# A change to a kernel

A Trainium2 kernel in raw Bass. Each change is traced through the code before it is run; then its result is given, and at the end why.

## The inputs

From the reference program:

~~~python
D_MODEL = 1024
BATCH = 1
SEQ = 256
DEPTH = 1
DEC_BATCH = 8
DEC_SEQ = 1
PAST_LEN = 1024
PAGE_SIZE = 128
N_HEADS = 16
N_KV_HEADS = 2
HEAD_DIM = 64
GROUP = N_HEADS // N_KV_HEADS
WINDOW = 128
ATTN_W = N_HEADS * HEAD_DIM
KV_W = N_KV_HEADS * HEAD_DIM
D_RNN = 1280
N_RNN_BLOCKS = 10
RNN_BLOCK = D_RNN // N_RNN_BLOCKS
CONV_W = 4
LRU_C = 8.0
N_EXPERTS = 32
TOP_K = 4
D_FF = 1024
SWIGLU_LIMIT = 7.0
SWIGLU_ALPHA = 1.702
MOE_BLOCK = 128
LN_EPS = 1e-5
DEEPNORM_ALPHA = (2 * DEPTH) ** 0.25
DEEPNORM_BETA = (8 * DEPTH) ** -0.25
PROJ_SPLITS = [ATTN_W, KV_W, KV_W, D_RNN, D_RNN, D_MODEL, D_MODEL]
PROJ_W = sum(PROJ_SPLITS)
kernel_name = "hybrid_swa_rglru_moe_deepnorm_step"
~~~

The reference program's inputs, by name, type and shape:

~~~text
x_prompt: float32 [1, 256, 1024]
x_sample: float32 [8, 1, 1024]
cache_k: float32 [1, 8, 128, 2, 64]
cache_v: float32 [1, 8, 128, 2, 64]
state_conv: float32 [1, 8, 3, 1280]
state_h: float32 [1, 8, 1280]
w_in: float32 [1, 1024, 5888]
attn_sinks: float32 [1, 16]
conv_w: float32 [1, 4, 1280]
conv_b: float32 [1, 1280]
rg_wa: float32 [1, 10, 128, 128]
rg_ba: float32 [1, 1280]
rg_wx: float32 [1, 10, 128, 128]
rg_bx: float32 [1, 1280]
rg_lambda: float32 [1, 1280]
w_attn_out: float32 [1, 1024, 1024]
w_rnn_out: float32 [1, 1280, 1024]
w_out: float32 [1, 1024, 1024]
ln1_g: float32 [1, 1024]
ln1_b: float32 [1, 1024]
w_router: float32 [1, 1024, 32]
b_router: float32 [1, 32]
w_up: float32 [1, 32, 1024, 2048]
b_up: float32 [1, 32, 2048]
w_down: float32 [1, 32, 1024, 1024]
b_down: float32 [1, 32, 1024]
ln2_g: float32 [1, 1024]
ln2_b: float32 [1, 1024]
~~~

## The kernel

This version passes the check below. Parts that the changes do not touch are left out, as marked.

~~~python
from contextlib import ExitStack
import numpy as np
import concourse.bass as bass
from concourse import mybir
F32 = mybir.dt.float32
F32R = mybir.dt.float32r
I32 = mybir.dt.int32
ALU = mybir.AluOpType
ACT = mybir.ActivationFunctionType
AX = mybir.AxisListType
P = 128
D = 1024
SEQ, DECB = 256, 8
T = SEQ + DECB
KD = D // P
TILES = [(0, 128), (128, 128), (256, 8)]
NH, NKV, HD = 16, 2, 64
# ... lines 18 to 20 left out
DR = 1280
RT = DR // P
CONV = 4
NE, TOPK, DFF = 32, 4, 1024
FT = 2 * DFF // P
LIMIT, SALPHA = 7.0, 1.702
ALPHA = 2.0 ** 0.25
EPS = 1e-5
PROJ = D + 2 * KVW + 2 * DR + 2 * D
CAP = 64
# ... lines 31 to 37 left out
RING = 6
SLOT = 2048
# ... lines 40 to 44 left out
C_ID, C_STACK, C_TRI, C_IOTA, C_DIST = 0, 128, 192, 320, 448
# ... lines 46 to 49 left out
C_W = C_EIDX + 1
# ... lines 51 to 58 left out
    for blk in range(2):
# ... lines 60 to 70 left out
def plan():
# ... lines 72 to 75 left out
    chunks, tiles = [], []
# ... lines 77 to 85 left out
    for name, what in (("r", "wa"), ("i", "wx")):
        chunks.append((what, 0))
# ... lines 88 to 104 stand in the diff
    chunks += [("wout", 2 * i) for i in range(4)] + [("ln1", 0), ("bup", 0)]
    return chunks, tiles, order, n_tiles_chunks
def build(nc, a):
    chunks, tiles, order, NPC = plan()
# ... lines 109 to 114 stand in the diff
    with ExitStack() as whole:
        def sb(name, shape, dt=F32, scope=whole):
            return scope.enter_context(nc.sbuf_tensor(name, shape, dt))
        def sem(name):
            return whole.enter_context(nc.semaphore(name))
        bank = [whole.enter_context(nc.psum_tensor(f"bank{i}", [P, 512], F32)) for i in range(8)]
        const = sb("const", [P, C_W])
        ident = const[:, C_ID:C_ID + P]
        stack = const[:, C_STACK:C_STACK + CAP]
        iota = const[:, C_IOTA:C_IOTA + P]
        raw = sb("raw", [P, RING, SLOT])
        xtok = sb("xtok", [P, 3, D])
# ... lines 127 to 133 left out
        stats = sb("stats", [P, 3, 12])
        mv = sb("mv", [P, 3, 2])
        sd = sb("sd", [P, 3])
        rstd = sb("rstd", [P, 3])
        warm = sb("warm", [P, 1])
        epsc = sb("epsc", [P, 1])
        early = ExitStack()
        xT = sb("xT", [P, KD, T], scope=early)
        first = ExitStack()
        parr = sb("parr", [80, P], scope=first)
        statr = sb("statr", [32, DR], scope=first)
# ... lines 145 to 149 left out
        stat = sb("stat", [P, RT, 32], scope=early)
        sink = sb("sink", [P, NH], scope=early)
        sinkc = sb("sinkc", [NH, 1], scope=early)
        wr = sb("wr", [P, KD, NE], scope=early)
        brb = sb("brb", [P, NE], scope=early)
# ... lines 155 to 165 left out
        otok = sb("otok", [P, 2, D], scope=early)
        oT = qT
        kc = sb("kc", [P, DECB, KVW], scope=early)
        vc = sb("vc", [P, DECB, KVW], scope=early)
        xrp = sb("xrp", [P, RT, T], scope=early)
        xrs = sb("xrs", [P, RT, DECB], scope=early)
        xc = sb("xc", [P, RT, T], scope=early)
        yr = sb("yr", [P, RT, T], scope=early)
        rg = sb("rg", [P, RT, T], scope=early)
        ig = sb("ig", [P, RT, T], scope=early)
        ga = sb("ga", [P, KD, T], scope=early)
        gb = sb("gb", [P, KD, T], scope=early)
        sg = sb("sg", [P, RT, T], scope=early)
        den = xrp
        hrec = xc
        sgf = sg[:, :, :].rearrange("p a b -> p (a b)")
        kcT = sgf[:, 0:1024].rearrange("p (b k) -> p b k", b=DECB)
        slog = sgf[0:NH, 1024:2048].rearrange("p (b k) -> p b k", b=DECB)
        qz = sgf[:, 2048:2176].rearrange("p (b h) -> p b h", b=DECB)
        pTs = sgf[:, 2176:2304].rearrange("p (b h) -> p b h", b=DECB)
# ... lines 186 to 192 stand in the diff
        rsm = rgf[:, 888:900].rearrange("p (i t) -> p i t", i=4)
        posmT = rgf[0:NE, 900:900 + T]
# ... lines 195 to 206 left out
        xh = sb("xh", [P, 3, D], F32R, scope=late)
        xl = sb("xl", [P, 3, D], F32R, scope=late)
        ysb = sb("ysb", [P, D], scope=late)
        gt = sb("gt", [P, T], scope=late)
        onehot = sb("onehot", [P, 3, 3 * CAP], F32R, scope=late)
# ... lines 212 to 216 left out
        yT = sb("yT", [P, KD, T], scope=late)
        late.close()
        s_const = sem("s_const")
        s_x = sem("s_x")
        s_par = sem("s_par")
# ... lines 222 to 224 left out
        s_bd = sem("s_bd")
# ... lines 226 to 229 left out
        x_turned = sem("x_turned")
        xT_ready = sem("xT_ready")
        par_turned = sem("par_turned")
        par_ready = sem("par_ready")
        tile_done = sem("tile_done")
        tile_evac = sem("tile_evac")
# ... lines 236 to 248 left out
        o_norm = sem("o_norm")
        o_turned = sem("o_turned")
        oT_ready = sem("oT_ready")
        conv_ready = sem("conv_ready")
        lam_in = sem("lam_in")
        lam_exp = sem("lam_exp")
        lam_ready = sem("lam_ready")
        gates_done = sem("gates_done")
        tanh_done = sem("tanh_done")
        ratio_ready = sem("ratio_ready")
        root_done = sem("root_done")
        decay_done = sem("decay_done")
        gelu_done = sem("gelu_done")
        y_rnn_ready = sem("y_rnn_ready")
        s_kt = sem("s_kt")
        s_kte = sem("s_kte")
        s_qz = sem("s_qz")
# ... lines 266 to 272 left out
        s_os = sem("s_os")
# ... lines 274 to 276 left out
        mix_done = sem("mix_done")
        pack_ready = sem("pack_ready")
        pack_turned = sem("pack_turned")
        rows_ready = sem("rows_ready")
        var_ready = sem("var_ready")
        sd_ready = sem("sd_ready")
        x1_ready = sem("x1_ready")
        x1_turned = sem("x1_turned")
        x1T_ready = sem("x1T_ready")
        logits_done = sem("logits_done")
# ... lines 287 to 306 left out
        xh_ready = sem("xh_ready")
        xl_ready = sem("xl_ready")
# ... lines 309 to 323 left out
        y_cleared = sem("y_cleared")
        final_done = sem("final_done")
        var2_ready = sem("var2_ready")
        sd2_ready = sem("sd2_ready")
        ln2_loaded = sem("ln2_loaded")
        fin_ready = sem("fin_ready")
        def slot(c):
            return raw[:, c % RING, :]
# ... lines 332 to 334 left out
        def chunk_ready(e, c):
            e.wait_ge(loaded[c % RING], 16 * loads(c))
        def low_ready(e, i, b):
            if i in ON_POOL:
# ... lines 339 to 344 stand in the diff
        block = whole.enter_context(nc.Block())
        @block.sync
        def _(sp):
# ... lines 348 to 353 left out
            def used(c):
                if c < NPC:
                    sp.wait_ge(tile_done, max(n for n in range(NT1) if tiles[n][2] == c) + 1)
                elif c < CH_RO:
                    sp.wait_ge(out_done, 2 * (c - CH_AO) + 2)
# ... lines 359 to 369 stand in the diff
                if kind == "win":
                    pieces = [(slot(c).rearrange("p (k n) -> p k n", k=KD), win[:, :, at0:at0 + 256])]
# ... lines 372 to 427 left out
        def _(pool):
# ... lines 429 to 448 left out
            with pool.Fori(0, blocks) as b:
                for i in ON_POOL:
                    pool.wait_ge(hi_ready, b * 12 + (i + 1))
                    pool.tensor_tensor(lo[:, i % SPLITS, :], slot(NCH + i), hi[:, i % SPLITS, :].bitcast(F32),
# ... lines 453 to 462 stand in the diff
                    else a[name][0].rearrange("(t p) -> t p", p=P)
                n = 40 if name == "conv_w" else RT
                act.dma_start(parr[r0:r0 + n, :], src).then_inc(s_par, 16)
                r0 += n
            act.dma_start(statr[0:24, :], a["state_conv"][0].rearrange("b j c -> (b j) c")).then_inc(s_par, 16)
            act.dma_start(statr[24:32, :], a["state_h"][0]).then_inc(s_par, 16)
# ... lines 469 to 472 left out
            act.dma_start(vc[0:P - 1, :, :], a["cache_v"][0, :, 1:WIN].rearrange("b w g d -> w b (g d)"))\
# ... lines 474 to 492 stand in the diff
                    last = act.activation(lg[:, h % 2, blk, :], lg[:, h % 2, blk, :], ACT.Exp,
                                          bias=negm[:, blk, h:h + 1], accum_out=rsum[:, blk, h:h + 1])
                last.then_inc(probs_ready, 1)
            for what, n in order:
                if what == "tile":
                    name, idx, _, _ = tiles[n]
# ... lines 499 to 507 left out
                    elif name in ("r", "i"):
# ... lines 509 to 511 left out
                        ins = act.activation((rg if name == "r" else ig)[:, idx, :], ps, ACT.Identity,
                                             bias=par[:, col:col + 1])
                    else:
# ... lines 515 to 520 stand in the diff
                    act.activation(ktok[:, :], bank[6][:, 256:384], ACT.Copy).then_inc(kv_ready, 1)
                    act.activation(kv8[:, :, :], bank[7][0:DECB, 0:256].rearrange("p (b n) -> p b n", b=2), ACT.Copy)\
                        .then_inc(kv_ready, 1)
                elif what == "step":
                    h = n - 1
                    if 0 <= h < NH:
# ... lines 527 to 529 left out
                        act.activation(pT[:, h % 2, :], bank[6][:, 0:384], ACT.Copy).then_inc(pT_ready, 1)
                    h = n - 2
                    if 0 <= h < NH:
                        act.wait_ge(pv_done, h + 1)
                        act.activation(otok[:, :, h * HD:(h + 1) * HD],
                                       bank[7][:, (h % 4) * P:(h % 4 + 1) * P].rearrange("p (b n) -> p b n", b=2),
                                       ACT.Copy).then_inc(o_ready, 1)
                    if n < NH:
                        exps(n)
# ... lines 539 to 544 stand in the diff
                            act.wait_ge(s_kt, j + 1)
# ... lines 546 to 548 left out
                    elif n == 1:
                        act.wait_ge(s_sm, 1)
                        act.activation(slog, slog, ACT.Exp).then_inc(s_ex, 1)
                        act.activation(srow[:, 1, :], srow[:, 1, :], ACT.Exp).then_inc(s_ex, 1)
                    elif n == 2:
# ... lines 554 to 599 stand in the diff
                    ins = act.activation(gx[:, h * 512:(h + 1) * 512], bank[6 + h][:, :], ACT.Copy)
# ... lines 601 to 616 left out
            with act.Fori(0, blocks) as b:
# ... lines 618 to 654 left out
                sigmoid(3)
# ... lines 656 to 683 stand in the diff
                if h == 0:
                    pe.wait_ge(kz_ready, 1)
                    pe.wait_ge(tile_evac, 10)
# ... lines 687 to 712 left out
            for what, n in order:
                if what == "tile":
# ... lines 715 to 718 left out
                    if n >= 4:
                        pe.wait_ge(tile_evac, n - 3)
                    if name in ("r", "i"):
                        pe.wait_ge(conv_ready, idx + 1 if name == "r" else RT)
                        last = pe.matmul(bank[n % 4][:, 0:T], slot(c)[:, idx * P:(idx + 1) * P], xc[:, idx, :],
                                         start=True, stop=True)
                    else:
                        w = slot(c).rearrange("p (k n) -> p k n", k=KD)
                        for k in range(KD):
# ... lines 728 to 733 stand in the diff
                    for blk in range(2):
                        pe.transpose(bank[6][:, blk * P:(blk + 1) * P], vT[:, blk * P:(blk + 1) * P], ident)
                    pe.transpose(bank[6][:, 256:384], kT[:, P:2 * P], ident)
                    pe.transpose(bank[7][0:DECB, 0:P], kT[:, SEQ:T], ident)
                    pe.transpose(bank[7][0:DECB, P:2 * P], vT[:, SEQ:T], ident).then_inc(kv_turned, 1)
                elif what == "step":
# ... lines 740 to 743 left out
                    if 0 <= n - 1 < NH:
# ... lines 745 to 750 stand in the diff
                        pe.wait_ge(scores_taken, NH)
# ... lines 752 to 755 left out
                    elif n == 1:
                        pe.wait_ge(s_kte, 2)
                        pe.wait_ge(s_qz, 1)
                        pe.wait_ge(o_ready, NH)
# ... lines 760 to 768 left out
                    else:
                        pe.wait_ge(s_pte, 1)
                        for b in range(DECB):
# ... lines 772 to 785 stand in the diff
                    pe.wait_ge(tile_evac, NT1)
                else:
                    pe.wait_ge(out_evac, m - 3)
                if m < 8:
                    c, half = CH_AO + m // 2, m % 2
                    w, src, kk = slot(c).rearrange("p (k n) -> p k n", k=KD), oT, KD
                else:
                    c, half = CH_RO + m - 8, 0
                    w, src, kk = slot(c)[:, 0:DR].rearrange("p (k n) -> p k n", k=RT), yr, RT
                    pe.wait_ge(y_rnn_ready, 1)
# ... lines 796 to 800 left out
            pe.wait_ge(pack_ready, 1)
            pe.wait_ge(oT_ready, 4)
            for g, (n0, n1) in enumerate(((0, 4), (4, 8), (8, 10))):
# ... lines 804 to 831 stand in the diff
                for u in range(t):
# ... lines 833 to 886 left out
            pe.wait_ge(xh_ready, 3)
            pe.wait_ge(xl_ready, 3)
            gather(0)
            gather(1)
# ... lines 891 to 897 stand in the diff
                    if j >= 2 and half == 0:
# ... lines 899 to 980 left out
        def _(dve):
            steps = [0]
            def link(ins):
                steps[0] += 1
                ins.then_inc(v, 1)
                dve.wait_ge(v, steps[0])
# ... lines 987 to 1033 left out
            def conv(n):
# ... lines 1035 to 1041 left out
                for j in range(1, CONV):
# ... lines 1043 to 1045 left out
                    ins = dve.scalar_tensor_tensor(out=os_, in0=src, scalar=w(j), in1=os_, op0=ALU.mult, op1=ALU.add)
                    if j < CONV - 1:
# ... lines 1048 to 1053 stand in the diff
                    if n < RT:
                        conv(n)
                elif what == "sample" and n == 0:
# ... lines 1057 to 1061 left out
                    last.then_inc(s_qz, 1)
# ... lines 1063 to 1082 left out
                elif what == "sample" and n == 3:
                    dve.wait_ge(s_pv, 1)
                    ps = bank[5][:, 0:P].rearrange("p (b h) -> p b h", b=DECB)
                    for g in range(2):
                        for q in range(2):
# ... lines 1088 to 1093 stand in the diff
                    dve.tensor_tensor(esk[:, :, :], negm[:, :, :],
                                      sink[:, :].unsqueeze(1).broadcast_to([P, 2, NH]), ALU.add).then_inc(den_in, 1)
# ... lines 1096 to 1098 left out
                    dve.wait_ge(o_ready, NH)
                    for blk in range(2):
# ... lines 1101 to 1125 stand in the diff
                ps = bank[m % 4][:, 0:T]
                if m < 8:
                    dve.tensor_tensor(ga[:, m, :], ga[:, m, :], ps, ALU.mult).then_inc(out_evac, 1)
                else:
                    f = m - 8
# ... lines 1131 to 1159 stand in the diff
                link(dve.max(m8[0:n, t, :], l))
                dve.tensor_scalar(rsm[0:n, 0, t:t + 1], m8[0:n, t, 0:1], -1.0, None, ALU.mult).then_inc(top_ready, 1)
                dve.tensor_scalar(R(1, t, n), l, v4, None, ALU.is_equal)
                link(dve.tensor_scalar(R(0, t, n), l, v4, None, ALU.is_gt))
                link(dve.tensor_reduce(rsm[0:n, 1, t:t + 1], R(0, t, n), AX.X, ALU.add))
                link(dve.tensor_scalar(rsm[0:n, 1, t:t + 1], rsm[0:n, 1, t:t + 1], -1.0, float(TOPK),
                                       ALU.mult, ALU.add))
                link(dve.tensor_tensor_scan(R(2, t, n), ones[0:n, 0:NE], R(1, t, n), 0.0, ALU.mult, ALU.add))
# ... lines 1168 to 1173 stand in the diff
                link(dve.tensor_tensor(R(5, t, n), R(5, t, n), R(4, t, n), ALU.mult))
                link(dve.tensor_reduce(rsm[0:n, 2, t:t + 1], R(5, t, n), AX.X, ALU.add))
# ... lines 1176 to 1202 left out
            dve.memset(negj[:, 0:NE], 0.0)
# ... lines 1204 to 1209 stand in the diff
            dve.wait_ge(table_done, 1)
# ... lines 1211 to 1213 left out
            for half in range(2):
                dst = bup[:, :, :].rearrange("p (j h f) n -> p j h f n", j=NG, h=2)[:, :, half, :, :]
                dve.tensor_scalar(dst, bank[5 + half][:, 0:8 * NB].rearrange("p (j f n) -> p j f n", j=NG, f=2),
# ... lines 1217 to 1228 stand in the diff
                ins.then_inc(done, 1)
            def gates(col, done):
# ... lines 1231 to 1233 left out
                ins.then_inc(done, 1)
            def add(d, count):
# ... lines 1236 to 1238 left out
            one_hot(bass.ds(1, 1), onehot_ready)
# ... lines 1240 to 1249 stand in the diff
                    inner[0] += 1
                    ins.then_inc(vm, 1)
                    dve.wait_ge(vm, b * CHAIN + inner[0])
                def split(i):
                    dve.wait_ge(hi_ready, b * 12 + (i + 1))
                    dve.tensor_tensor(lo[:, i % SPLITS, :], slot(NCH + i), hi[:, i % SPLITS, :].bitcast(F32),
                                      ALU.subtract).then_inc(lo_ready, 1)
# ... lines 1257 to 1307 left out
            dve.wait_ge(gated_turned, blocks + 1)
# ... lines 1309 to 1318 stand in the diff
OUTS = [("o_yp", (1, SEQ, D)), ("o_ys", (DECB, 1, D)), ("o_kp", (1, 1, WIN, NKV, HD)), ("o_vp", (1, 1, WIN, NKV, HD)),
# ... lines 1320 to 1335 left out
~~~

## The check

Each version is built for the chip and then run in the instruction-level simulator with its race detector on. The run must end, and the outputs must be finite and agree with the reference within bounds. A version can fail by a data race, a semaphore race, a deadlock, NaN or inf, wrong values, a read of memory that it has not written, or a refusal by the build. The simulator fills memory that was never written with NaN and refuses most reads of bytes that still belong to an earlier tile.

## Change 1, to the kernel above

~~~diff
--- before.py
+++ after.py
@@ -88,17 +88,19 @@
         tiles.extend((name, n, len(chunks) - 1, 0) for n in range(RT))
     section("ga", off_ga, D)
     section("gb", off_gb, D)
+    placed = {("yr", 8): ("sample", 0), ("yr", 9): ("sample", 1), ("i", 9): ("sample", 2), ("ga", 0): ("sample", 3),
+              ("ga", 1): ("gate", 0), ("ga", 3): ("oturn", 0), ("ga", 5): ("gate", 1)}
     order = []
     step = 0
     for n, (name, idx, _, _) in enumerate(tiles):
         order.append(("tile", n))
-        if n == 3:
-            order.append(("kvturn", 0))
-        if name == "yr" or (name in ("ga", "gb") and step < NH + 2):
+        if n in (3, 5):
+            order.append(("parturn", 0) if n == 3 else ("kvturn", 0))
+        if name in ("xr", "yr") and step < NH + 2:
             order.append(("step", step))
             step += 1
-        if name == "gb" and idx in (2, 3, 5, 7):
-            order.append(("sample", (2, 3, 5, 7).index(idx)))
+        if (name, idx) in placed:
+            order.append(placed[name, idx])
     assert step == NH + 2
     n_tiles_chunks = len(chunks)
     chunks += [("wao", 256 * i) for i in range(4)] + [("wro", P * i) for i in range(8)]
@@ -109,6 +111,7 @@
     NCH = len(chunks)
     CH_AO, CH_RO, CH_OUT, CH_LN, CH_BUP = NPC, NPC + 4, NPC + 12, NPC + 16, NPC + 17
     NT1 = len(tiles)
+    N_GATES = max(n for n in range(NT1) if tiles[n][0] == "i") + 1
     def flat(name):
         ap = a[name]
         return ap[0]
@@ -186,7 +189,7 @@
         srow = sb("srow", [NH, 4, DECB], scope=early)
         pack = sb("pack", [P, RT, 20], scope=early)
         lamt = sb("lamt", [P, 8, RT], scope=early)
-        rgf = rg[:, :, :].rearrange("p a b -> p (a b)")
+        rgf = sgf[:, 1024:RT * T]
         rt = rgf[:, 0:768].rearrange("p (i t e) -> p i t e", i=8, t=3)
         lgt = rgf[:, 768:864].rearrange("p (t e) -> p t e", t=3)
         m8 = rgf[:, 864:888].rearrange("p (t e) -> p t e", t=3)
@@ -339,6 +342,7 @@
                 e.wait_ge(lo_pool_ready, b * len(ON_POOL) + (ON_POOL.index(i) + 1))
             else:
                 e.wait_ge(lo_ready, b * len(ON_DVE) + (ON_DVE.index(i) + 1))
+        TURN_TO = (0, 1, 6, 7, 0)
         CBANK = (6, 7)
         LOADED0 = [16 * loads(NCH + i) for i in range(12)]
         PER_BLOCK = [16 * (loads(NCH + i + 12) - loads(NCH + i)) for i in range(12)]
@@ -359,11 +363,15 @@
                 elif c < CH_OUT:
                     sp.wait_ge(out_done, 8 + c - CH_RO + 1)
                 elif c < CH_LN:
-                    sp.wait_ge(mix_done, c - CH_OUT + 1)
+                    sp.wait_ge(mix_done, 3)
                 elif c == CH_LN:
                     sp.wait_ge(x1_ready, 3)
                 else:
                     sp.wait_ge(table_done, 1)
+            sp.dma_start(const[:, :], a["consts"]).then_inc(s_const, 16)
+            for t in range(2):
+                sp.dma_start(xtok[:, t, :], a["x_prompt"][0, t * P:(t + 1) * P, :]).then_inc(s_x, 16)
+            sp.dma_start(xtok[0:DECB, 2, :], a["x_sample"][:, 0, :]).then_inc(s_x, 16)
             for c, (kind, at0) in enumerate(chunks):
                 if c >= RING:
                     used(c - RING)
@@ -453,10 +461,6 @@
                                        ALU.subtract).then_inc(lo_pool_ready, 1)
         @block.scalar
         def _(act):
-            act.dma_start(const[:, :], a["consts"]).then_inc(s_const, 16)
-            for t in range(2):
-                act.dma_start(xtok[:, t, :], a["x_prompt"][0, t * P:(t + 1) * P, :]).then_inc(s_x, 16)
-            act.dma_start(xtok[0:DECB, 2, :], a["x_sample"][:, 0, :]).then_inc(s_x, 16)
             r0 = 0
             for name in ("conv_w", "conv_b", "rg_ba", "rg_bx", "rg_lambda"):
                 src = a[name][0].rearrange("j (t p) -> (j t) p", p=P) if name == "conv_w" \
@@ -474,19 +478,17 @@
                 .then_inc(s_cache, 16)
             act.dma_start(wr[:, :, :], flat("w_router").rearrange("(k p) e -> p k e", p=P)).then_inc(s_bd, 16)
             act.dma_start(brb[:, :], a["b_router"].partition_broadcast(P)).then_inc(s_bd, 16)
-            def turned_x(ready, done):
-                for g in range(5):
-                    act.wait_ge(ready, g + 1)
-                    if g < 4:
-                        t, d0 = g // 2, 4 * (g % 2)
-                        act.activation(xT[:, d0:d0 + 4, t * P:(t + 1) * P],
-                                       bank[g][:, :].rearrange("p (d n) -> p d n", d=4), ACT.Copy).then_inc(done, 1)
-                    else:
-                        act.activation(xT[:, :, SEQ:T], bank[4][:, 0:64].rearrange("p (d n) -> p d n", d=KD),
-                                       ACT.Copy).then_inc(done, 1)
-            turned_x(x_turned, xT_ready)
-            act.wait_ge(lam_in, 1)
-            act.activation(lamt[:, 2, :], lamt[:, 1, :], ACT.Exp, scale=-1.0).then_inc(lam_exp, 1)
+            def turned_x(g, frm, ready, done):
+                act.wait_ge(ready, g + 1)
+                if g < 4:
+                    t, d0 = g // 2, 4 * (g % 2)
+                    act.activation(xT[:, d0:d0 + 4, t * P:(t + 1) * P],
+                                   bank[frm][:, :].rearrange("p (d n) -> p d n", d=4), ACT.Copy).then_inc(done, 1)
+                else:
+                    act.activation(xT[:, :, SEQ:T], bank[frm][:, 0:64].rearrange("p (d n) -> p d n", d=KD),
+                                   ACT.Copy).then_inc(done, 1)
+            for g in range(5):
+                turned_x(g, g, x_turned, xT_ready)
             def exps(h):
                 act.wait_ge(max_ready, h + 1)
                 for blk in range(2):
@@ -515,6 +517,8 @@
                         ins = act.activation({"yr": yr, "ga": ga, "gb": gb}[name][:, idx, :], ps, ACT.Copy)
                     ins.then_inc(tile_evac, 1)
                 elif what == "kvturn":
+                    act.wait_ge(lam_in, 1)
+                    act.activation(lamt[:, 2, :], lamt[:, 1, :], ACT.Exp, scale=-1.0).then_inc(lam_exp, 1)
                     act.wait_ge(kv_turned, 1)
                     act.activation(vtok[:, :, :], bank[6][:, 0:256].rearrange("p (b n) -> p b n", b=2), ACT.Copy)\
                         .then_inc(kv_ready, 1)
@@ -539,6 +543,35 @@
                     if n == NH + 1:
                         act.wait_ge(den_in, 1)
                         act.activation(esk[:, :, :], esk[:, :, :], ACT.Exp).then_inc(sinkexp, 1)
+                elif what == "parturn":
+                    pass
+                elif what == "gate" and n == 0:
+                    act.wait_ge(tile_evac, N_GATES)
+                    act.activation(rg[:, :, :], rg[:, :, :], ACT.Sigmoid).then_inc(gates_done, 1)
+                    act.wait_ge(gates_done, 1)
+                    act.wait_ge(lam_ready, 1)
+                    act.wait_ge(s_os, 1)
+                    for n_ in range(RT):
+                        act.activation(sg[:, n_, :], rg[:, n_, :], ACT.Tanh, scale=lamt[:, 7, n_:n_ + 1])\
+                            .then_inc(tanh_done, 1)
+                    act.activation(ig[:, :, :], ig[:, :, :], ACT.Sigmoid).then_inc(gates_done, 1)
+                elif what == "gate":
+                    act.wait_ge(tanh_done, RT)
+                    for n_ in range(RT):
+                        act.activation(rg[:, n_, :], rg[:, n_, :], ACT.Exp, scale=lamt[:, 6, n_:n_ + 1])\
+                            .then_inc(decay_done, 1)
+                    act.activation(yr[:, :, :], yr[:, :, :], ACT.Gelu_apprx_tanh).then_inc(gelu_done, 1)
+                    act.wait_ge(ratio_ready, 1)
+                    act.activation(sg[:, :, :], sg[:, :, :], ACT.Sqrt, scale=2.0).then_inc(root_done, 1)
+                elif what == "oturn":
+                    for g in range(4):
+                        act.wait_ge(o_turned, g + 1)
+                        if g == 0:
+                            act.wait_ge(s_qz, 1)
+                        blk, d0 = g // 2, 4 * (g % 2)
+                        act.activation(oT[:, d0:d0 + 4, blk * P:(blk + 1) * P],
+                                       bank[4 + g][:, :].rearrange("p (d n) -> p d n", d=4), ACT.Copy)\
+                            .then_inc(oT_ready, 1)
                 else:
                     if n == 0:
                         for j in range(2):
@@ -554,46 +587,27 @@
                         act.wait_ge(s_ptt, 1)
                         act.activation(pTs, bank[4][:, 0:P].rearrange("p (b h) -> p b h", b=DECB), ACT.Copy)\
                             .then_inc(s_pte, 1)
-            for g in range(4):
-                act.wait_ge(o_turned, g + 1)
-                if g == 0:
-                    act.wait_ge(s_qz, 1)
-                blk, d0 = g // 2, 4 * (g % 2)
-                act.activation(oT[:, d0:d0 + 4, blk * P:(blk + 1) * P],
-                               bank[4 + g][:, :].rearrange("p (d n) -> p d n", d=4), ACT.Copy).then_inc(oT_ready, 1)
             act.wait_ge(tile_evac, NT1)
-            act.activation(rg[:, :, :], rg[:, :, :], ACT.Sigmoid).then_inc(gates_done, 1)
-            act.wait_ge(gates_done, 1)
-            act.wait_ge(lam_ready, 1)
-            act.wait_ge(s_os, 1)
-            for n in range(RT):
-                act.activation(sg[:, n, :], rg[:, n, :], ACT.Tanh, scale=lamt[:, 7, n:n + 1]).then_inc(tanh_done, 1)
-            act.activation(ig[:, :, :], ig[:, :, :], ACT.Sigmoid).then_inc(gates_done, 1)
             act.activation(ga[:, :, :], ga[:, :, :], ACT.Sigmoid).then_inc(gates_done, 1)
             act.activation(gb[:, :, :], gb[:, :, :], ACT.Sigmoid).then_inc(gates_done, 1)
-            act.wait_ge(tanh_done, RT)
-            for n in range(RT):
-                act.activation(rg[:, n, :], rg[:, n, :], ACT.Exp, scale=lamt[:, 6, n:n + 1]).then_inc(decay_done, 1)
-            act.activation(yr[:, :, :], yr[:, :, :], ACT.Gelu_apprx_tanh).then_inc(gelu_done, 1)
-            act.wait_ge(ratio_ready, 1)
-            act.activation(sg[:, :, :], sg[:, :, :], ACT.Sqrt, scale=2.0).then_inc(root_done, 1)
             for g, (c0, w) in enumerate(((0, 512), (512, 512), (1024, 256))):
                 act.wait_ge(pack_turned, g + 1)
                 act.activation(rows[:, c0:c0 + w], bank[5 + g][0:20, 0:w], ACT.Copy).then_inc(rows_ready, 1)
-            def roots(ready, done):
-                for t, (_, n) in enumerate(TILES):
-                    act.wait_ge(ready, t + 1)
-                    act.activation(sd[0:n, t:t + 1], mv[0:n, t, 1:2], ACT.Sqrt, bias=epsc[0:n, :]).then_inc(done, 1)
-            roots(var_ready, sd_ready)
-            turned_x(x1_turned, x1T_ready)
+            def root(t, ready, done):
+                n = TILES[t][1]
+                act.wait_ge(ready, t + 1)
+                act.activation(sd[0:n, t:t + 1], mv[0:n, t, 1:2], ACT.Sqrt, bias=epsc[0:n, :]).then_inc(done, 1)
+            for t, (_, n) in enumerate(TILES):
+                root(t, var_ready, sd_ready)
+                for g in ((0, 1), (2, 3), (4,))[t]:
+                    turned_x(g, TURN_TO[g], x1_turned, x1T_ready)
+                act.activation(xh[0:n, t, :], xtok[0:n, t, :], ACT.Copy).then_inc(xh_ready, 1)
             for t, (_, n) in enumerate(TILES):
                 act.wait_ge(top_ready, t + 1)
                 act.activation(rt[0:n, 5, t, :], lgt[0:n, t, :], ACT.Exp, bias=rsm[0:n, 0, t:t + 1])\
                     .then_inc(exp_ready, 1)
             act.wait_ge(table_ready, 1)
             blocks = act.value_load(tablei[0:1, NB:NB + 1], min_val=NE, max_val=NB)
-            for t, (_, n) in enumerate(TILES):
-                act.activation(xh[0:n, t, :], xtok[0:n, t, :], ACT.Copy).then_inc(xh_ready, 1)
             def take_gather(count):
                 act.wait_ge(gathered, count)
                 for h in range(2):
@@ -656,28 +670,25 @@
                 take_turned(b + 2)
             take_y(blocks)
             take_gt(blocks + 2)
-            roots(var2_ready, sd2_ready)
+            for t in range(3):
+                root(t, var2_ready, sd2_ready)
         @block.tensor
         def _(pe):
             pe.wait_ge(s_const, 16)
             pe.wait_ge(s_x, 48)
-            def turn_x(done, first_wait=None):
-                for g in range(4):
+            def turn_x(g, to, done):
+                if g < 4:
                     t, d0 = g // 2, 4 * (g % 2)
                     for j in range(4):
-                        last = pe.transpose(bank[g][:, j * P:(j + 1) * P], xtok[:, t, (d0 + j) * P:(d0 + j + 1) * P],
+                        last = pe.transpose(bank[to][:, j * P:(j + 1) * P], xtok[:, t, (d0 + j) * P:(d0 + j + 1) * P],
                                             ident)
-                    last.then_inc(done, 1)
-                for d in range(KD):
-                    last = pe.transpose(bank[4][:, d * 8:d * 8 + 8], xtok[0:DECB, 2, d * P:(d + 1) * P],
-                                        ident[0:DECB, 0:DECB])
+                else:
+                    for d in range(KD):
+                        last = pe.transpose(bank[to][:, d * 8:d * 8 + 8], xtok[0:DECB, 2, d * P:(d + 1) * P],
+                                            ident[0:DECB, 0:DECB])
                 last.then_inc(done, 1)
-            turn_x(x_turned)
-            pe.wait_ge(s_par, 16 * 7)
-            pe.transpose(bank[5][:, 0:80], parr[:, :], ident[0:80, 0:80]).then_inc(par_turned, 1)
-            for n in range(RT):
-                last = pe.transpose(bank[6][:, n * 32:(n + 1) * 32], statr[:, n * P:(n + 1) * P], ident[0:32, 0:32])
-            last.then_inc(par_turned, 1)
+            for g in range(5):
+                turn_x(g, g, x_turned)
             pe.wait_ge(xT_ready, 5)
             def scores(h):
                 g, par_ = h // GROUP, h % 2
@@ -728,6 +739,13 @@
                             last = pe.matmul(bank[n % 4][:, 0:T], w[:, k, half * P:(half + 1) * P], xT[:, k, :],
                                              start=k == 0, stop=k == KD - 1)
                     last.then_inc(tile_done, 1)
+                elif what == "parturn":
+                    pe.wait_ge(s_par, 16 * 7)
+                    pe.transpose(bank[5][:, 0:80], parr[:, :], ident[0:80, 0:80]).then_inc(par_turned, 1)
+                    for k in range(RT):
+                        last = pe.transpose(bank[6][:, k * 32:(k + 1) * 32], statr[:, k * P:(k + 1) * P],
+                                            ident[0:32, 0:32])
+                    last.then_inc(par_turned, 1)
                 elif what == "kvturn":
                     pe.wait_ge(tile_evac, 2)
                     pe.wait_ge(par_ready, 2)
@@ -745,6 +763,17 @@
                         turn_probs(n - 1)
                     if 0 <= n - 2 < NH:
                         weigh(n - 2)
+                elif what == "gate":
+                    pass
+                elif what == "oturn":
+                    pe.wait_ge(o_norm, 2)
+                    pe.wait_ge(s_os, 1)
+                    for g in range(4):
+                        blk, d0 = g // 2, 4 * (g % 2)
+                        for j in range(4):
+                            last = pe.transpose(bank[4 + g][:, j * P:(j + 1) * P], otok[:, blk, (d0 + j) * P:(d0 + j + 1) * P],
+                                                ident)
+                        last.then_inc(o_turned, 1)
                 else:
                     if n == 0:
                         pe.wait_ge(s_new, 32)
@@ -772,14 +801,6 @@
                             last = pe.matmul(bank[5][:, b * NH:(b + 1) * NH], vc[:, b, :], pTs[:, b, :],
                                              start=True, stop=True)
                         last.then_inc(s_pv, 1)
-            pe.wait_ge(o_norm, 2)
-            pe.wait_ge(s_os, 1)
-            for g in range(4):
-                blk, d0 = g // 2, 4 * (g % 2)
-                for j in range(4):
-                    last = pe.transpose(bank[4 + g][:, j * P:(j + 1) * P], otok[:, blk, (d0 + j) * P:(d0 + j + 1) * P],
-                                        ident)
-                last.then_inc(o_turned, 1)
             pe.wait_ge(oT_ready, 4)
             for m in range(16):
                 if m < 4:
@@ -804,28 +825,42 @@
                 for n in range(n0, n1):
                     last = pe.transpose(bank[5 + g][0:20, (n - n0) * P:(n - n0 + 1) * P], pack[:, n, :], ident)
                 last.then_inc(pack_turned, 1)
-            mix = [(bank[4], bank[5]), (bank[6], bank[7]), (bank[0], bank[1])]
+            mix = [(bank[4], bank[5]), (bank[6], bank[7]), (bank[2], bank[3])]
             pe.wait_ge(merged_ready, 8)
             pe.wait_ge(rows_ready, 3)
-            for cc in range(4):
-                chunk_ready(pe, CH_OUT + cc)
-                w = slot(CH_OUT + cc).rearrange("p (k n) -> p k n", k=2)
-                for kk in range(2):
-                    k = 2 * cc + kk
-                    for t, (t0, n) in enumerate(TILES):
-                        for h in range(2):
-                            last = pe.matmul(mix[t][h][0:n, :], ga[:, k, t0:t0 + n], w[:, kk, h * 512:(h + 1) * 512],
-                                             start=k == 0, stop=k == KD - 1)
-                last.then_inc(mix_done, 1)
-            pe.wait_ge(x1_ready, 3)
-            turn_x(x1_turned)
-            pe.wait_ge(x1T_ready, 5)
-            pe.wait_ge(s_bd, 32)
-            for t, (t0, n) in enumerate(TILES):
+            def mix_tile(t, k0, k1):
+                t0, n = TILES[t]
+                for k in range(k0, k1):
+                    chunk_ready(pe, CH_OUT + k // 2)
+                    w = slot(CH_OUT + k // 2).rearrange("p (k n) -> p k n", k=2)
+                    for h in range(2):
+                        last = pe.matmul(mix[t][h][0:n, :], ga[:, k, t0:t0 + n],
+                                         w[:, k % 2, h * 512:(h + 1) * 512], start=k == 0, stop=k == KD - 1)
+                if k1 == KD:
+                    last.then_inc(mix_done, 1)
+            def logits(t):
+                t0, n = TILES[t]
+                pe.wait_ge(x1T_ready, (2, 4, 5)[t])
                 for k in range(KD):
                     last = pe.matmul(bank[5][0:n, t * NE:(t + 1) * NE], xT[:, k, t0:t0 + n], wr[:, k, :],
                                      start=k == 0, stop=k == KD - 1)
-            last.then_inc(logits_done, 1)
+                last.then_inc(logits_done, 1)
+            mix_tile(0, 0, KD)
+            mix_tile(1, 0, KD)
+            pe.wait_ge(x1_ready, 1)
+            turn_x(0, TURN_TO[0], x1_turned)
+            turn_x(1, TURN_TO[1], x1_turned)
+            mix_tile(2, 0, KD // 2)
+            pe.wait_ge(s_bd, 32)
+            logits(0)
+            pe.wait_ge(x1_ready, 2)
+            turn_x(2, TURN_TO[2], x1_turned)
+            turn_x(3, TURN_TO[3], x1_turned)
+            mix_tile(2, KD // 2, KD)
+            logits(1)
+            pe.wait_ge(x1_ready, 3)
+            turn_x(4, TURN_TO[4], x1_turned)
+            logits(2)
             pe.wait_ge(mask_ready, 3)
             mask = lambda t, n: rt[0:n, 4, t, :]
             for t, (t0, n) in enumerate(TILES):
@@ -891,7 +926,7 @@
             turn_gathered(1)
             pe.sem_inc(split_free, SPLITS)
             pe.sem_inc(gated_turned, 1)
-            pe.wait_ge(y_cleared, 1)
+            pe.wait_ge(y_cleared, 2)
             with pe.Fori(0, blocks) as b:
                 def up(i):
                     j, half = i // 2, i % 2
@@ -1048,6 +1083,26 @@
                         link(ins)
                     else:
                         ins.then_inc(conv_ready, 1)
+            def recurrence():
+                dve.wait_ge(tanh_done, RT)
+                link(dve.tensor_copy(pack[:, :, 0:3], xrp[:, :, SEQ:SEQ + 3]))
+                link(dve.tensor_scalar(den[:, :, :], sg[:, :, :], 1.0, None, ALU.add))
+                link(dve.reciprocal(den[:, :, :], den[:, :, :]))
+                dve.tensor_tensor(sg[:, :, :], sg[:, :, :], den[:, :, :], ALU.mult).then_inc(ratio_ready, 1)
+                dve.wait_ge(gates_done, 2)
+                link(dve.tensor_tensor(ig[:, :, :], ig[:, :, :], xc[:, :, :], ALU.mult))
+                dve.wait_ge(root_done, 1)
+                link(dve.tensor_tensor(ig[:, :, :], ig[:, :, :], sg[:, :, :], ALU.mult))
+                dve.wait_ge(decay_done, RT)
+                for n in range(RT):
+                    dve.tensor_tensor_scan(hrec[:, n, 0:SEQ], rg[:, n, 0:SEQ], ig[:, n, 0:SEQ], 0.0, ALU.mult, ALU.add)
+                link(dve.tensor_tensor(hrec[:, :, SEQ:T], rg[:, :, SEQ:T], stat[:, :, 24:32], ALU.mult))
+                link(dve.tensor_tensor(hrec[:, :, SEQ:T], hrec[:, :, SEQ:T], ig[:, :, SEQ:T], ALU.add))
+                dve.wait_ge(gelu_done, 1)
+                dve.tensor_tensor(yr[:, :, :], yr[:, :, :], hrec[:, :, :], ALU.mult).then_inc(y_rnn_ready, 1)
+                dve.tensor_copy(pack[:, :, 3:4], hrec[:, :, SEQ - 1:SEQ])
+                dve.tensor_copy(pack[:, :, 4:12], xrs[:, :, :])
+                dve.tensor_copy(pack[:, :, 12:20], hrec[:, :, SEQ:T]).then_inc(pack_ready, 1)
             for what, n in order:
                 if what == "step" and n < NH:
                     softmax_head(n)
@@ -1088,6 +1143,8 @@
                             dst = oT[q * 64:q * 64 + 64, 4 * g:4 * g + 4, SEQ:T].rearrange("p f b -> p b f")
                             last = dve.tensor_copy(dst, ps[g * 64:g * 64 + 64, :, 8 * g + q:8 * g + 8:2])
                     last.then_inc(s_os, 1)
+                elif what == "gate" and n == 1:
+                    recurrence()
                 if what == "step" and n == NH + 1:
                     dve.wait_ge(probs_ready, NH)
                     dve.wait_ge(max_ready, NH)
@@ -1101,25 +1158,6 @@
                         o = otok[:, blk, :].rearrange("p (h d) -> p h d", h=NH)
                         dve.tensor_tensor(o, o, esk[:, blk, :].unsqueeze(2).broadcast_to([P, NH, HD]), ALU.mult)\
                             .then_inc(o_norm, 1)
-            dve.wait_ge(tanh_done, RT)
-            link(dve.tensor_copy(pack[:, :, 0:3], xrp[:, :, SEQ:SEQ + 3]))
-            link(dve.tensor_scalar(den[:, :, :], sg[:, :, :], 1.0, None, ALU.add))
-            link(dve.reciprocal(den[:, :, :], den[:, :, :]))
-            dve.tensor_tensor(sg[:, :, :], sg[:, :, :], den[:, :, :], ALU.mult).then_inc(ratio_ready, 1)
-            dve.wait_ge(gates_done, 2)
-            link(dve.tensor_tensor(ig[:, :, :], ig[:, :, :], xc[:, :, :], ALU.mult))
-            dve.wait_ge(root_done, 1)
-            link(dve.tensor_tensor(ig[:, :, :], ig[:, :, :], sg[:, :, :], ALU.mult))
-            dve.wait_ge(decay_done, RT)
-            for n in range(RT):
-                dve.tensor_tensor_scan(hrec[:, n, 0:SEQ], rg[:, n, 0:SEQ], ig[:, n, 0:SEQ], 0.0, ALU.mult, ALU.add)
-            link(dve.tensor_tensor(hrec[:, :, SEQ:T], rg[:, :, SEQ:T], stat[:, :, 24:32], ALU.mult))
-            link(dve.tensor_tensor(hrec[:, :, SEQ:T], hrec[:, :, SEQ:T], ig[:, :, SEQ:T], ALU.add))
-            dve.wait_ge(gelu_done, 1)
-            dve.tensor_tensor(yr[:, :, :], yr[:, :, :], hrec[:, :, :], ALU.mult).then_inc(y_rnn_ready, 1)
-            dve.tensor_copy(pack[:, :, 3:4], hrec[:, :, SEQ - 1:SEQ])
-            dve.tensor_copy(pack[:, :, 4:12], xrs[:, :, :])
-            dve.tensor_copy(pack[:, :, 12:20], hrec[:, :, SEQ:T]).then_inc(pack_ready, 1)
             dve.wait_ge(gates_done, 4)
             for m in range(16):
                 dve.wait_ge(out_done, m + 1)
@@ -1131,29 +1169,26 @@
                     dve.tensor_tensor(gb[:, f, :], gb[:, f, :], ps, ALU.mult).then_inc(out_evac, 1)
                     dve.wait_ge(out_evac, m + 1)
                     dve.tensor_tensor(ga[:, f, :], ga[:, f, :], gb[:, f, :], ALU.add).then_inc(merged_ready, 1)
-            def norm(psums, var_sem, sd_sem, g_row, b_row, done):
-                for t, (_, n) in enumerate(TILES):
-                    for h in range(2):
-                        x = xtok[0:n, t, h * 512:(h + 1) * 512]
-                        link(dve.scalar_tensor_tensor(out=x, in0=x, scalar=ALPHA, in1=psums[t][h][0:n, :],
-                                                      op0=ALU.mult, op1=ALU.add))
-                        link(dve.bn_stats(stats[0:n, t, h * 6:h * 6 + 6], x))
-                    dve.bn_aggr(mv[0:n, t, :], stats[0:n, t, :]).then_inc(var_sem, 1)
-                for t, (_, n) in enumerate(TILES):
-                    x = xtok[0:n, t, :]
-                    dve.wait_ge(sd_sem, t + 1)
-                    link(dve.reciprocal(rstd[0:n, t:t + 1], sd[0:n, t:t + 1]))
-                    link(dve.tensor_scalar(x, x, mv[0:n, t, 0:1], rstd[0:n, t:t + 1], ALU.subtract, ALU.mult))
-                    link(dve.tensor_tensor(x, x, g_row[0:n, :], ALU.mult))
-                    dve.tensor_tensor(x, x, b_row[0:n, :], ALU.add).then_inc(done, 1)
-            dve.wait_ge(mix_done, 4)
-            chunk_ready(dve, CH_LN)
-            norm([(bank[4], bank[5]), (bank[6], bank[7]), (bank[0], bank[1])], var_ready, sd_ready,
-                 slot(CH_LN)[:, 0:D], slot(CH_LN)[:, D:2 * D], x1_ready)
-            dve.wait_ge(logits_done, 1)
-            dve.wait_ge(s_bd, 32)
+            def moments(t, psums, var_sem):
+                n = TILES[t][1]
+                for h in range(2):
+                    x = xtok[0:n, t, h * 512:(h + 1) * 512]
+                    link(dve.scalar_tensor_tensor(out=x, in0=x, scalar=ALPHA, in1=psums[h][0:n, :],
+                                                  op0=ALU.mult, op1=ALU.add))
+                    link(dve.bn_stats(stats[0:n, t, h * 6:h * 6 + 6], x))
+                dve.bn_aggr(mv[0:n, t, :], stats[0:n, t, :]).then_inc(var_sem, 1)
+            def normalise(t, sd_sem, g_row, b_row, done):
+                n = TILES[t][1]
+                x = xtok[0:n, t, :]
+                dve.wait_ge(sd_sem, t + 1)
+                link(dve.reciprocal(rstd[0:n, t:t + 1], sd[0:n, t:t + 1]))
+                link(dve.tensor_scalar(x, x, mv[0:n, t, 0:1], rstd[0:n, t:t + 1], ALU.subtract, ALU.mult))
+                link(dve.tensor_tensor(x, x, g_row[0:n, :], ALU.mult))
+                dve.tensor_tensor(x, x, b_row[0:n, :], ALU.add).then_inc(done, 1)
             R = lambda i, t, n: rt[0:n, i, t, :]
-            for t, (_, n) in enumerate(TILES):
+            def select(t):
+                n = TILES[t][1]
+                dve.wait_ge(logits_done, t + 1)
                 l = lgt[0:n, t, :]
                 v4 = m8[0:n, t, TOPK - 1:TOPK]
                 link(dve.tensor_tensor(l, bank[5][0:n, t * NE:(t + 1) * NE], brb[0:n, :], ALU.add))
@@ -1168,6 +1203,19 @@
                 link(dve.scalar_tensor_tensor(out=R(3, t, n), in0=R(2, t, n), scalar=rsm[0:n, 1, t:t + 1],
                                               in1=R(1, t, n), op0=ALU.is_le, op1=ALU.mult))
                 dve.tensor_tensor(R(4, t, n), R(0, t, n), R(3, t, n), ALU.add).then_inc(mask_ready, 1)
+            chunk_ready(dve, CH_LN)
+            dve.wait_ge(s_bd, 32)
+            mixed = [(bank[4], bank[5]), (bank[6], bank[7]), (bank[2], bank[3])]
+            for t in range(3):
+                dve.wait_ge(mix_done, t + 1)
+                moments(t, mixed[t], var_ready)
+                normalise(t, sd_ready, slot(CH_LN)[:, 0:D], slot(CH_LN)[:, D:2 * D], x1_ready)
+                if t == 1:
+                    select(0)
+                    dve.memset(onehot[:, :, :].bitcast(F32), 0.0)
+            select(1)
+            select(2)
+            dve.memset(yT[:, :, :], 0.0)
             dve.wait_ge(mask_ready, 3)
             for t, (_, n) in enumerate(TILES):
                 dve.wait_ge(exp_ready, t + 1)
@@ -1204,6 +1252,11 @@
             dve.tensor_tensor(negj[:, NE:NB], ohw[:, 2, :], ohw[:, 1, :], ALU.mult)
             dve.tensor_copy(selm[:, 0:NE], ident[0:NE, 0:NE])
             dve.tensor_copy(selm[:, NE:NB], ohw[:, 1, :])
+            dve.wait_ge(xh_ready, 3)
+            for t, (_, n) in enumerate(TILES):
+                dve.tensor_tensor(xl[0:n, t, :], xtok[0:n, t, :], xh[0:n, t, :].bitcast(F32), ALU.subtract)\
+                    .then_inc(xl_ready, 1)
+            dve.memset(bank[4][:, :], 0.0).then_inc(y_cleared, 1)
             dve.wait_ge(route_turned, 1)
             dve.tensor_copy(posmT[:, :], bank[0][0:NE, 0:T])
             dve.tensor_copy(gateT[:, :], bank[1][0:NE, 0:T]).then_inc(routeT_ready, 1)
@@ -1217,12 +1270,9 @@
                                   float(half), None, ALU.add)
             dve.tensor_copy(tablei[0:1, 0:NB], bank[7][0:1, 32:32 + NB])
             link(dve.tensor_scalar(tablei[0:1, NB:NB + 1], bank[7][0:1, 16:17], float(NE), None, ALU.add))
+            dve.memset(bank[5][:, :], 0.0).then_inc(y_cleared, 1)
+            dve.wait_ge(y_cleared, 2)
             dve.wait_ge(s_out, 16 * N_OUT)
-            link(dve.memset(yT[:, :, :], 0.0))
-            link(dve.memset(onehot[:, :, :].bitcast(F32), 0.0))
-            link(dve.memset(bank[4][:, :], 0.0))
-            dve.memset(bank[5][:, :], 0.0).then_inc(y_cleared, 1)
-            dve.wait_ge(y_cleared, 1)
             def one_hot(col, done):
                 for t, (_, n) in enumerate(TILES):
                     ins = dve.tensor_scalar(onehot[0:n, t, CAP:2 * CAP], iota[0:n, 0:CAP], posb[0:n, col, t], None, ALU.is_equal)
@@ -1240,10 +1290,6 @@
             dve.sem_inc(hT_taken, 2)
             dve.sem_inc(table_ready, 1)
             blocks = dve.value_load(tablei[0:1, NB:NB + 1], min_val=NE, max_val=NB)
-            dve.wait_ge(xh_ready, 3)
-            for t, (_, n) in enumerate(TILES):
-                dve.tensor_tensor(xl[0:n, t, :], xtok[0:n, t, :], xh[0:n, t, :].bitcast(F32), ALU.subtract)\
-                    .then_inc(xl_ready, 1)
             with dve.Fori(0, blocks) as b:
                 inner = [0]
                 def chain(ins):
@@ -1309,10 +1355,11 @@
             gates(bass.ds(blocks, 1), gated_ready)
             for d in range(KD):
                 add(d, blocks * 8 + (d + 1))
-            dve.wait_ge(final_done, 3)
             dve.wait_ge(ln2_loaded, 48)
-            norm([(bank[0], bank[1]), (bank[2], bank[3]), (bank[4], bank[5])], var2_ready, sd2_ready,
-                 raw[:, 0, 0:D], raw[:, 0, D:2 * D], fin_ready)
+            for t in range(3):
+                dve.wait_ge(final_done, t + 1)
+                moments(t, (bank[2 * t], bank[2 * t + 1]), var2_ready)
+                normalise(t, sd2_ready, raw[:, 0, 0:D], raw[:, 0, D:2 * D], fin_ready)
 INS = ["x_prompt", "x_sample", "cache_k", "cache_v", "state_conv", "state_h", "w_in", "attn_sinks", "conv_w", "conv_b",
        "rg_wa", "rg_ba", "rg_wx", "rg_bx", "rg_lambda", "w_attn_out", "w_rnn_out", "w_out", "ln1_g", "ln1_b",
        "w_router", "b_router", "w_up", "b_up", "w_down", "b_down", "ln2_g", "ln2_b"]
~~~

### Trace

1. The hunks, in order.
 - `plan`: attention steps move onto `xr`/`yr` tiles; `placed` positions samples, gates and oturn; parturn goes at tile 3, kvturn at tile 5.
 - `N_GATES` is new. `rgf` moves from `rg` to `sgf[:, 1024:RT * T]`. `TURN_TO = (0, 1, 6, 7, 0)` is new.
 - SP: chunks from CH_OUT wait for `mix_done` 3; const and x loads move from ACT to SP.
 - ACT: `turned_x` works per group; lam exp moves to kvturn; gate, oturn and parturn branches appear; roots, turns and the `xh` copies interleave.
 - PE: `turn_x` works per group; parturn, gate and oturn branches; `mix_tile`, `logits`; tile 2 of mix uses banks 2 and 3; `y_cleared` waits for 2.
 - DVE: `recurrence()` runs at gate 1; `moments`, `normalise`, `select`; memsets of `onehot`, `yT` and banks 4 and 5 move; `xl` moves earlier; the final norm runs per tile.

2. Run of `order`. `pe.wait_ge(tile_evac, 10)` for head 0 points to k, v and eight q tiles first. The full section list is left out; with ten tiles each of xr, yr, r and i, the first xr is tile 10 and the last i is tile 49. Steps 0..9 follow xr 0..9, and steps 10..17 follow yr 0..7. `step == NH + 2` holds. Then come sample 0 (yr 8), sample 1 (yr 9), sample 2 (i 9), sample 3 (ga 0), gate 0 (ga 1), oturn (ga 3) and gate 1 (ga 5). ACT, PE and DVE walk the same list, and samples still follow every step.

3. Does the later parturn starve anyone? PE tiles 0..3 need no evacuation (`if n >= 4`), so parturn is reached. It writes banks 5 and 6, and kvturn holds `pe.wait_ge(par_ready, 2)` before reusing bank 6. ACT waits `lam_in` at kvturn, after evacuating tiles 0..5. DVE supplies lam_in from `par_turned`, which PE has posted by then. The DVE lines between are left out. `parr` and `statr` lie in a scope that closes early; what overlays them is left out too.

4. Conv with its step. `conv(n)` now follows step n, just behind tile xr n. PE holds r tiles on `conv_ready, idx + 1` and i tiles on RT. The wait inside `conv` is left out. A per-tile threshold is met by tile xr n, which precedes step n; a threshold on all xr tiles would block DVE while PE awaits later softmaxes. The printed lines do not decide it. Likewise, who issues `s_new` is not shown.

5. Gate 0. ACT waits for `tile_evac, N_GATES` = 50, and it has already walked ga 1, so this passes. The sigmoid of `rg` is followed by `gates_done` 1, then `s_os` before tanh writes `sg`. `sg` holds kcT, slog, qz and pTs, whose last reader is PE at sample 3; DVE posts `s_os` after `s_pv`. Sample 3 lies before gate 0 in order, so no cycle forms.

6. Gate 1 against `recurrence()`. ACT: `tanh_done` 10, ten exps into `rg`, gelu on `yr`, then `ratio_ready` 1. DVE: `tanh_done` 10, pack copy of `xrp`, then `den` over xrp, then `ratio_ready`. DVE next waits gates_done 2 (rg, ig), root_done 1, decay_done 10 and gelu_done 1. All are posted by ACT without another DVE wait except ratio_ready. `hrec` overwrites `xc`, read by PE in the r and i tiles; ACT's wait for 50 evacuations comes before the tanh that DVE awaits. `gates_done` later reaches 4 through ga and gb, after `tile_evac, NT1`.

7. oturn. PE waits `o_norm` 2 and `s_os` 1, then writes banks 4..7. DVE has read bank 5 for sample 3 before s_os. Projection tiles use `bank[n % 4]`, banks 0..3, hence disjoint. ACT writes `oT = qT` after o_turned and s_qz. `pe.wait_ge(oT_ready, 4)` remains before the output products.

8. Mix banks. Output products use `m % 4`; `merged_ready` 8 means all are read. Tile 0 takes banks 4/5, tile 1 takes 6/7, tile 2 takes 2/3. The rows turn used 5, 6 and 7, and `rows_ready` 3 closes that. Turns 0 and 1 use banks 0/1, free since merged_ready. Turns 2 and 3 use 6/7 after `x1_ready` 2, which follows moments(1). Turn 4 reuses bank 0; PE passed `x1T_ready` 2 in logits(0) first. The half group of tile 2 stays in banks 2/3, and no other `start` touches those banks, so its bits survive.

9. Bank 5 for logits. logits(0) follows x1T_ready 2, so moments(0) has read it. Next, logits(1) writes columns 32:64 while select(0) may read columns 0:32 of the same bank. Does anything order them? DVE posts x1_ready 2 before `select(0)`; PE then needs only x1_ready 2 and `x1T_ready` 4 from ACT. No semaphore connects select(0)'s read to logits(1). The PSUM page of the Trainium skill counts a TensorE write against a VectorE read of one bank and quadrant as a collision when they coincide. The bytes are disjoint. In time, PE must do eight transposes, eight 512-column products for tile 2 and wait for ACT's copies, while the DVE read of 32 columns comes at once, with logits_done 1 already posted. logits(2) against select(1) has the same shape: PE goes through turn 4 and an ACT copy first. The collision is possible by ordering but remote by timing. The passing code also packs four heads into slots of bank 7 (`(h % 4) * P`); its wait is left out.

10. Deadlock in the new sequence. PE: mix 0, mix 1, x1_ready 1. DVE: mix_done 1, moments(0), sd_ready 1 from ACT `root(0)`, x1_ready 1. ACT turns 0 and 1 and copies xh 0. PE logits(0), then x1_ready 2. DVE moments(1) needs mix_done 2, already posted. DVE select(0) needs logits_done 1, which PE posts without needing x1_ready 2. DVE tile 2 needs mix_done 3, posted after x1_ready 2. Last, x1_ready 3, turn 4, logits_done 3. No cycle. `top_ready` is consumed by ACT after its tile loop, and select never waits for exps.

11. SP. Chunks whose slots held CH_OUT..CH_OUT+3 wait mix_done 3. CH_LN reuses the slot of CH_LN-6, an output-product chunk, so DVE's `chunk_ready(dve, CH_LN)` does not depend on mix_done. CH_BUP does not either.

12. Routing scratch. `rgf` has 2640 - 1024 = 1616 columns; the printed views end at 900 + 264 = 1164. The rest are left out. `sg` is last read in the recurrence, inside a `link` whose wait proves that read complete before select writes, so there is room for reuse. Moving away from `rg` fits with `xh`, `onehot` and `yT` now being written while routing is live.

13. Early writes to late buffers. ACT writes `xh[t]` after x1_turned; DVE clears onehot after select(0) and yT after select(2). All formerly came after `s_out`, whose wait now follows these clears. Which early buffers lie beneath is settled by omitted allocations. `ga`, `wr`, `xT` and output sources are live at that time; no printed address shows overlap.

14. `xl` waits xh_ready 3, and ACT's copies do not wait for `select(1)` or any later DVE step. `y_cleared` reaches 2 via the banks 4 and 5 memsets; bank 5's comes after the table read of `bank[5 + half]` on the same queue, and PE waits for 2. Whether routing has other users of bank 4 is not settled by the printed lines. Memsets are fp32 writes to PSUM, legal for VectorE.

15. Final norm. `final_done, t + 1` opens banks 2t and 2t+1; ACT's three roots follow in the same order. The order in which PE posts final_done is left out.

16. Weighing. Printed waits form no cycle, and every moved access has an ordering chain except the one bank 5 overlap, which touches disjoint columns and is well separated in time. The riskiest new access with a closing line is turn 4 into bank 0, closed by `pe.wait_ge(x1T_ready, (2, 4, 5)[t])`. Hidden overlays (step 13) and bank 5 (step 9) keep a race as the likeliest failure. The forecast is a pass, held with moderate confidence.

Verdict before the run: it passes the check (chance of passing: 66 in 100).

### Result

The version failed with a data race.

~~~text
PsumBankConflict: PSUM bank conflict (core 0): PE WRITE(bank5) and the earlier DVE READ(bank5) both use PSUM bank 5, partitions 0-31, and nothing orders them: the earlier instruction is DVE instruction #260 and engine PE is only synchronized with DVE instructions through #259.
Prior Instruction I-3021 : DVE TensorTensor wait:S[logits_done]>=1 out=[dt.float32@sg_set+1792:[[2640, 128], [1, 32]]] in=[dt.float32@bank5_set:[[512, 128], [1, 32]], dt.float32@brb_set:[[32, 128], [1, 32]]] op=AluOpType.add  update:S[v]++1
Current Instruction I-2067 :  PE Matmult wait:S[x1T_ready]>=4 out=[dt.float32@bank5_set+32:[[512, 128], [1, 32]]] in=[dt.float32@wr_set:[[256, 128], [1, 32]], dt.float32@xT_set+128:[[2112, 128], [1, 128]]] start_tensor_calc=True stop_tensor_calc=False tile_size=(128, 128) tile_position=(0, 0) 
~~~

## Trying a fix

Step 9 found it: DVE #260 is `select(0)` reading bank 5; the PE Matmult writing `bank5_set+32` is `logits(1)`, holding only `x1T_ready` 4. Disjoint columns and distance in time do not order them. `top_ready` follows that read, and covers `logits(2)` too.

~~~diff
--- before.py
+++ after.py
@@ -842,4 +842,6 @@
                 t0, n = TILES[t]
                 pe.wait_ge(x1T_ready, (2, 4, 5)[t])
+                if t:
+                    pe.wait_ge(top_ready, t)
                 for k in range(KD):
                     last = pe.matmul(bank[5][0:n, t * NE:(t + 1) * NE], xT[:, k, t0:t0 + n], wr[:, k, :],
~~~

`select(t - 1)` posts `top_ready` t only after `link` has completed its bank 5 read, so both later logits groups are ordered. No cycle forms: `select(0)` needs only `logits_done` 1, and `select(1)` needs `mix_done` 3 and `logits_done` 2, all posted before PE's matching wait. The remaining risk is a second fault past this point, in the early `onehot`, `yT` and `xl` writes or the bank 4 memset, whose overlays and other users are left out. Chance of passing: 77 in 100.

The patched version passed the check.

The run confirms that the `top_ready` wait orders `logits(1)` and `logits(2)` behind the reads, a cure that keeps the per-tile scheme; the patched version was not run on a chip. It gives up overlap with the preceding `select` through its `max` and `top_ready` post, past the read. "needs only `logits_done` 1" is false: `select(0)` also follows `mix_done` 2 and `sd_ready` 2, which hold no cycle either.

## Why change 1 failed

The deciding rule is on the PSUM page: order is needed per bank and quadrant, so disjoint columns do not excuse it. The parent had one `logits_done` after all tiles, so DVE read only once every write was complete. The page reports error 1004 and wrong reads when such accesses coincide, so a run on a chip can go wrong; whether they would coincide here was not run.

The trace in hindsight. Step 9 wrote "No semaphore connects select(0)'s read to logits(1)", then set this aside as "remote by timing". That the checker weighs durations was assumed; a race detector looks for order, and the PSUM page asks for a semaphore guard by bank and quadrant. The printed order of `x1_ready` 2 before `select(0)` was enough to forecast a data race.

Step 9 also says the read "comes at once, with logits_done 1 already posted". PE does issue `logits(0)` before `logits(1)`, but that post only lets the read start; nothing makes the read end before `logits(1)` writes. Its remark on four heads in bank 7 proves nothing, as it leaves their wait unexamined.

Step 16 speaks of "the one bank 5 overlap", yet step 9 had two: `logits(2)` against `select(1)` has the same gap, since `x1_ready` 3 precedes `select(1)`. The patched version closes both. Step 16 weighed an unordered pair as a low probability when it settles the verdict.

To carry over. When a change splits one completion signal over tiles that share a PSUM bank and quadrant into one signal per tile, check that the next tile's PE write is ordered after the previous tile's read there. Disjoint columns and a comfortable time gap do not order the two.
